# A change to a kernel

A Trainium2 kernel in Tile. Each change is traced through the code before it is run; then its result is given, and at the end why.

## The inputs

From the reference program:

~~~python
D_MODEL = 1024
BATCH = 1
SEQ = 1024
DEPTH = 1
HEAD_DIM = 64
ROPE_THETA = 10000.0
EPS = 1e-6
ATTN_SCALE = HEAD_DIM ** -0.5
Q_BLOCK = 128
DSA_HEADS = 8
DSA_Q_RANK = 256
DSA_KV_RANK = 128
IDX_HEADS = 8
IDX_DIM = 64
IDX_SCALE = IDX_HEADS ** -0.5 * IDX_DIM ** -0.5
DSA_TOPK_MAX = 256
NSA_HEADS = 8
NSA_KV_HEADS = 2
NSA_GROUP = NSA_HEADS // NSA_KV_HEADS
CMP_BLOCK = 32
CMP_STRIDE = 16
SLC_BLOCK = 64
SLC_COUNT = 16
WINDOW = 512
FORCE_BONUS = 1e4
MIX_WIDTH = DSA_HEADS * HEAD_DIM + NSA_HEADS * HEAD_DIM
IN_SIZES = (DSA_Q_RANK, DSA_KV_RANK, IDX_DIM, IDX_HEADS,
            NSA_HEADS * HEAD_DIM, 3 * 2 * NSA_KV_HEADS * HEAD_DIM, NSA_HEADS * 3)
IN_WIDTH = sum(IN_SIZES)
MEM_LEN = 256
XATTN_HEADS = 4
XATTN_HEAD_DIM = 128
D_FF = 4 * D_MODEL
kernel_name = "hybrid_dsa_nsa_memory_block"
~~~

The reference program's inputs, by name, type and shape:

~~~text
x: float32 [1, 1024, 1024]
mem: float32 [1, 256, 1024]
norm1_g: float32 [1, 1024]
w_in: float32 [1, 1024, 1760]
dsa_cq_g: float32 [1, 256]
dsa_ckv_g: float32 [1, 128]
w_dsa_uq: float32 [1, 256, 512]
w_dsa_ukv: float32 [1, 128, 128]
w_idx_q: float32 [1, 256, 512]
idx_k_ln_g: float32 [1, 64]
idx_k_ln_b: float32 [1, 64]
dsa_qn_g: float32 [1, 64]
dsa_kn_g: float32 [1, 64]
nsa_cmp_pe: float32 [1, 2, 32, 64]
w_nsa_cmp: float32 [1, 2, 32, 64, 64]
nsa_qn_g: float32 [1, 64]
nsa_kn_g: float32 [1, 3, 64]
w_out: float32 [1, 1024, 1024]
norm2_g: float32 [1, 1024]
mem_norm_g: float32 [1, 1024]
w_xq: float32 [1, 1024, 512]
w_xk: float32 [1, 1024, 512]
w_xv: float32 [1, 1024, 512]
xq_norm_g: float32 [1, 128]
xk_norm_g: float32 [1, 128]
w_xo: float32 [1, 512, 1024]
norm3_g: float32 [1, 1024]
w_ff_in: float32 [1, 1024, 4096]
w_ff_out: float32 [1, 4096, 1024]
~~~

## The kernel

This version passes the check below. Parts that the changes do not touch are left out, as marked.

~~~python
import math
from contextlib import ExitStack
import numpy as np
import concourse.bass as bass
import concourse.tile as tile
from concourse import mybir
F32 = mybir.dt.float32
F32R = mybir.dt.float32r
BF16 = mybir.dt.bfloat16
U32 = mybir.dt.uint32
I32 = mybir.dt.int32
I16 = mybir.dt.int16
U16 = mybir.dt.uint16
AF = mybir.ActivationFunctionType
ALU = mybir.AluOpType
AX = mybir.AxisListType
PSUM = bass.MemoryType.PSUM
DRAM = bass.MemoryType.DRAM
P = 128
L = 1024
DM = 1024
NT = L // P
BLOCKS = ((0, 2), (2, 3), (5, 3))
EPS = 1e-6
NEG = -1e30
TOPK = 256
IDX_SCALE = 8 ** -0.5 * 64 ** -0.5
XSCALE = 128 ** -0.5
NCMP = 63
KG = 2
NS = 8
RINGS = {
    "p1": {"x4": 4, "relu": 2, "wraw": 3, "whi": 5, "wlo": 4, "c8": 2, "c4": 2, "kraw": 8, "pc": 2},
    "dn": {"x4": 2, "b4": 3, "h": 8, "relu": 2, "wraw": 3, "whi": 6, "wlo": 5},
    "d2": {"x4": 2, "b4": 3, "h": 8, "relu": 2, "wraw": 3, "whi": 6, "wlo": 6},
}
PSUMS = {"p1": {"D": 4, "M": 4}, "main": {"S": 2, "PT": 2, "PV": 1, "D": 2, "M": 1}}
TAGS = {"p1": ("D", "M"), "dn": ("D", "M"), "d2": ("S", "PT")}
PLAN_HEAD = ("ag", "av")
PLAN_MAIN = ("ag",)
PLAN_TAIL = ("ag", "av", "ag")
SLC, WIN, DSA, IDX = 0, 2, 4, 5
_INS = ["x", "mem", "norm1_g", "w_in", "dsa_cq_g", "dsa_ckv_g", "w_dsa_uq", "w_dsa_ukv", "w_idx_q", "idx_k_ln_g",
        "idx_k_ln_b", "dsa_qn_g", "dsa_kn_g", "nsa_cmp_pe", "w_nsa_cmp", "nsa_qn_g", "nsa_kn_g", "w_out", "norm2_g",
        "mem_norm_g", "w_xq", "w_xk", "w_xv", "xq_norm_g", "xk_norm_g", "w_xo", "norm3_g", "w_ff_in", "w_ff_out"]
def shape_constants():
# ... lines 47 to 57 left out
    window[:, :128] = np.where(i[None, :] > i[:, None], 0.0, NEG)
    tt = np.arange(L).reshape(NT, P)
    n = np.arange(64)
    cm = np.where((n[None, None, :] * 16 + 31 <= tt[:, :, None]) & (n < NCMP), 0.0, NEG).astype(np.float32)
    return {
        "c_ident": np.eye(P, dtype=np.float32),
        "c_cos": np.ascontiguousarray(c2.reshape(NT, P, 64).transpose(1, 0, 2)),
        "c_sin": np.ascontiguousarray(s2.reshape(NT, P, 64).transpose(1, 0, 2)),
        "c_ccos": np.concatenate([c2[end], c2[end]], 0),
        "c_csin": np.concatenate([s2[end], s2[end]], 0),
        "c_causal": causal,
        "c_window": window,
        "c_cmask": np.ascontiguousarray(cm.transpose(1, 0, 2)),
    }
TC_ARGS = {"schedule_with_timeline_sim": True}
T_ATT = (40.0, 170.0, 260.0)
T_MEM, T_DENSE, SPLIT1, HEAD = 25.0, 110.0, 200.0, 80.0
def drain(gen):
    for _ in gen:
        pass
def merge(a, b):
    (ga, ta), (gb, tb) = a, b
    da = db = 0.0
    la = lb = True
    while la or lb:
        if la and (not lb or da * tb <= db * ta):
            w = next(ga, None)
            la = w is not None
            da += w or 0.0
        else:
            w = next(gb, None)
            lb = w is not None
            db += w or 0.0
def chain(*gens):
    for x in gens:
        yield from x
def alternate(*streams):
    streams = list(streams)
    i = 0
    while streams:
        i %= len(streams)
        w = next(streams[i], None)
        if w is None:
            streams.pop(i)
        else:
            i += 1
            yield w
def take(gen, amount):
    done = 0.0
    while done < amount:
        w = next(gen, None)
        if w is None:
            return
        done += w
        yield w
def build(nc, tc, I, C, out):
    v, s, g, te = nc.vector, nc.scalar, nc.gpsimd, nc.tensor
    ctx = ExitStack()
    W = {n: I[n][0] for n in I}
    cst = ctx.enter_context(tc.tile_pool(name="cst", bufs=1))
    dr = ctx.enter_context(tc.tile_pool(name="dr", bufs=1, space=DRAM))
    psum = {"pool": None, "n": None}
    at_pool = tc.tile_pool(name="at", bufs=1, side="right", reuse_waits="tile")
    at = at_pool.__enter__()
    p1_pool, p1_psum = tc.tile_pool(name="p1", bufs=1, reuse_waits="tile"), tc.tile_pool(name="ps1", bufs=1, space=PSUM)
    p1 = p1_pool.__enter__()
    psum.update(pool=p1_psum.__enter__(), n=PSUMS["p1"])
    def pst(tag, shape):
        return psum["pool"].tile(shape, F32, tag=tag, name="ps" + tag, bufs=psum["n"][tag])
    def ring(pool, tag, shape, dt=F32):
        n = RINGS[pool.name if isinstance(pool.name, str) else "dn"][tag]
        return pool.tile(shape, dt, tag=tag, name=tag, bufs=n)
    def row(ap):
        return ap[None, :]
    def const(name, shape, pool=cst):
        t = pool.tile(shape, F32, tag=name, name=name)
        nc.sync.dma_start(t, C[name])
        return t
    def const16(name, shape):
        t = at.tile(shape, BF16, tag=name, name=name)
        f = ring(p1, "x4", shape)
        nc.sync.dma_start(f, C[name])
        v.tensor_copy(t, f)
        return t
    def bcast(name, src, w):
        t = cst.tile([P, w], F32, tag=name, name=name)
        nc.sync.dma_start(t, src.to_broadcast([P, w]))
        return t
    def swap(x):
        return halves(x)[..., ::-1, :]
    def halves(x):
        if len(x.shape) == 2:
            return x.rearrange("p (j i) -> p j i", j=2)
        return x.rearrange("p h (j i) -> p h j i", j=2)
    def mm(o, a, b, start, stop):
        te.matmul(o, a, b, start=start, stop=stop)
    def small(pool, tag, w, dt=F32, bufs=2, p=P):
        return pool.tile([p, w], dt, tag=tag, name=tag, bufs=bufs)
    ident = const("c_ident", [P, P])
    mhalf = cst.tile([P, 1], F32, tag="mhalf", name="mhalf")
    v.memset(mhalf, -0.5)
    def rsqrt_of(pool, ss, n, w, tag):
        ms = small(pool, tag + "ms", w)
        v.tensor_scalar(ms, ss, 1.0 / n, EPS, op0=ALU.mult, op1=ALU.add)
        r = small(pool, tag + "r", w)
        g.tensor_tensor(r, ms, mhalf[:, 0:1].to_broadcast([P, w]), op=ALU.pow)
        return r
    def split_ps(src, hi, lo):
        s.activation(hi, src, AF.Copy)
        v.tensor_tensor(lo, src, hi, op=ALU.subtract)
    plan = {"i": 0, "w": PLAN_MAIN}
    def split_w(raw, hi, lo):
        h, l = plan["w"][plan["i"] % len(plan["w"])]
        plan["i"] += 1
        if h == "a":
            s.activation(hi, raw, AF.Copy)
        elif h == "v":
            v.tensor_copy(hi, raw)
        else:
            g.tensor_scalar(hi, raw, 1.0, 1.0, op0=ALU.mult, op1=ALU.mult)
        (v if l == "v" else g).tensor_tensor(lo, raw, hi, op=ALU.subtract)
    def load_w(pool, shape, *srcs):
        raw = ring(pool, "wraw", shape)
        for dst, src in srcs:
            nc.sync.dma_start(dst(raw), src)
        hi, lo = ring(pool, "whi", shape, F32R), ring(pool, "wlo", shape, F32R)
        split_w(raw, hi, lo)
        return hi, lo
    def to_T(pool, x_t, hi, lo, nk):
        for c in range(0, nk, 4):
            m = min(4, nk - c)
            pt = pst(TAGS[pool.name][1], [P, m, P])
            for j in range(m):
                te.transpose(pt[:, j, :], x_t[:, (c + j) * P:(c + j + 1) * P], ident)
            split_ps(pt, hi[:, c:c + m, :], lo[:, c:c + m, :])
    def norm_T(pool, x_t, gb, hi, lo):
        ss = small(pool, "nss", 1)
        xn = ring(pool, "x4", [P, DM])
        s.activation(xn, x_t, AF.Square, accum_out=ss)
        r = rsqrt_of(pool, ss, DM, 1, "n")
        v.scalar_tensor_tensor(xn, x_t, r[:, 0:1], gb, op0=ALU.mult, op1=ALU.mult)
        to_T(pool, xn, hi, lo, DM // P)
    def gemm(pool, xhi, xlo, nk, nt, wsrc, chunks, consume):
        for ci, parts in enumerate(chunks):
            w = sum(n for _, n in parts)
# ... lines 203 to 222 left out
    def xT(pool, nt):
        xh = pool.tile([P, DM // P, nt * P], F32R, tag="xh", name="xh")
        xl = pool.tile([P, DM // P, nt * P], F32R, tag="xl", name="xl")
        return (xh, xl, lambda t, k: xh[:, k, t * P:(t + 1) * P], lambda t, k: xl[:, k, t * P:(t + 1) * P],
                lambda t: (xh[:, :, t * P:(t + 1) * P], xl[:, :, t * P:(t + 1) * P]))
    def gain(pool, src, tag="x4"):
        gb = ring(pool, tag, [P, DM])
        nc.sync.dma_start(gb, row(src).to_broadcast([P, DM]))
        return gb
    cos = const("c_cos", [P, NT, 64], at)
    sin = const("c_sin", [P, NT, 64], at)
    qg = at.tile([P, 3, 64], F32, tag="qg", name="qg")
# ... lines 235 to 237 left out
    qgs = at.tile([P, 3, 64], F32, tag="qgs", name="qgs")
# ... lines 239 to 242 left out
    cmask = const16("c_cmask", [P, NT, 64])
    qraw = [[[dr.tile([P, 4, 256], F32, tag=f"q{k}{t}{c}", name=f"q{k}{t}{c}") for c in range(2)] for t in range(2)]
            for k in range(3)]
    oT_dr = [[dr.tile([P, P], F32, tag=f"o{t}{c}", name=f"o{t}{c}") for c in range(8)] for t in range(NT)]
    KX = [[dr.tile([P, 2, 256], F32R, tag=f"KX{a}{c}", name=f"KX{a}{c}") for c in range(2)] for a in range(2)]
    VX = [[dr.tile([P, 2, 256], F32R, tag=f"VX{a}{c}", name=f"VX{a}{c}") for c in range(2)] for a in range(2)]
    xo_dr = [dr.tile([P, 512], F32, tag=f"xo{t}", name=f"xo{t}") for t in range(NT)]
    def project(pool, pe, st):
# ... lines 251 to 261 left out
        KT = []
# ... lines 263 to 276 left out
        def stage_q(k, c, t, pt):
            if t % 4 == 0:
                qst[:] = [ring(pool, "x4", [P, 4, 256])]
            s.activation(qst[0][:, t % 4, :], pt, AF.Copy)
            if t % 4 == 3:
                nc.sync.dma_start(qraw[k][t // 4][c], qst[0])
        def consume(ci, t, pt):
            T = t0 + t
# ... lines 285 to 316 left out
            if ci in (5, 6):
                b = ci - 5
                V = st["V"][b]
                s.activation(kraw[t][:, 2 * b:2 * b + 2, :], pt[:, :128].rearrange("p (a d) -> p a d", d=64), AF.Copy)
                split_ps(pt[:, 128:256].rearrange("p (a d) -> p a d", d=64), V[:, T, :, 0, :], V[:, T, :, 1, :])
        def w_in(chunks, first):
            return gemm(pool, xhf, xlf, DM // P, nt, W["w_in"], chunks,
                        lambda ci, t, pt: consume(ci + first, t, pt))
# ... lines 325 to 330 left out
        def consume_kv(ci, t, pt):
            s.activation(kraw[t][:, DSA, :], pt[:, :64], AF.Copy)
            split_ps(pt[:, 64:128], st["Vd"][:, t0 + t, 0, :], st["Vd"][:, t0 + t, 1, :])
        yield from gemm(pool, lambda t, k: ckv[0][:, t, :], lambda t, k: ckv[1][:, t, :], 1, nt,
                        W["w_dsa_ukv"], [[(0, 128)]], consume_kv)
        def k_prep():
            for t in range(nt):
                T = t0 + t
# ... lines 339 to 366 left out
    def compress(pool, KT, pe, st, ctab):
        nm = NT * 8
        wc = W["w_nsa_cmp"].rearrange("k l d e -> k d l e")
        for kv in range(2):
# ... lines 371 to 393 left out
            cT = small(pool, "cT", P, p=64).rearrange("p (a n) -> p a n", a=2)
            s.activation(cT, cp[0:64], AF.Identity, bias=cb[:, 1:2])
            c1 = ring(pool, "relu", [P, 2, nm])[0:64]
            s.activation(c1, cp[64:128], AF.Copy)
            v.tensor_tensor(cT[:, :, 0:nm - 1], cT[:, :, 0:nm - 1], c1[:, :, 1:nm], op=ALU.add)
            p2 = pst("M", [P, P])
            if kv == 0:
                te.transpose(p2[:, 0:64], cT.rearrange("p a n -> p (a n)"), ident[0:64, 0:64])
                ta = ring(pool, "relu", [P, 6, 64])
                ss = small(pool, "kcss", 1)
                s.activation(ta[:, 0, :], p2[:, 0:64], AF.Copy)
                s.activation(ta[:, 1, :], p2[:, 0:64], AF.Square, accum_out=ss)
                r = rsqrt_of(pool, ss, 64, 1, "kc")
                v.tensor_tensor(ta[:, 1, :], ta[:, 0, :], ctab[:, 0, :], op=ALU.mult)
                v.tensor_tensor(halves(ta[:, 2, :]), swap(ta[:, 0, :]), halves(ctab[:, 1, :]), op=ALU.mult)
                v.tensor_tensor(ta[:, 1, :], ta[:, 1, :], ta[:, 2, :], op=ALU.add)
                kcd = ta[:, 4:6, :]
                v.tensor_scalar(kcd, ta[:, 1:2, :].to_broadcast([P, 2, 64]), r[:, 0:1], None, op0=ALU.mult)
                p3 = pst("M", [P, 2, 64])
                te.transpose(p3.rearrange("p a n -> p (a n)"), kcd.rearrange("p a n -> p (a n)"), ident)
                Kc = st["Kc"]
                s.activation(Kc, p3, AF.Copy)
                v.tensor_tensor(Kc[64:128], p3[64:128], Kc[64:128], op=ALU.subtract)
            else:
                Vc = st["Vc"]
                for gg in range(2):
                    te.transpose(p2[0:64, gg * 64:(gg + 1) * 64], cT[:, gg, :], ident[0:64, 0:64])
                split_ps(p2[0:64, :].rearrange("p (a d) -> p a d", a=2), Vc[:, :, 0, :], Vc[:, :, 1, :])
            yield 1.0
    def q_prep(aw, t, kind, hg):
        q = small(aw, "qin", 256).rearrange("p (h d) -> p h d", d=64)
        nc.sync.dma_start(q, qraw[kind][t // 4][hg][:, t % 4, :].rearrange("p (h d) -> p h d", d=64))
        ta = small(aw, "qta", 256, bufs=1).rearrange("p (h d) -> p h d", d=64)
        tb = small(aw, "qtb", 256, bufs=1).rearrange("p (h d) -> p h d", d=64)
        scl = None
        if kind == 2:
            A, B = cos[:, t, :], sin[:, t, :]
        else:
            tab = small(aw, "qtab", 128).rearrange("p (a d) -> p a d", d=64)
            g.tensor_tensor(tab[:, 0, :], cos[:, t, :], qg[:, kind, :], op=ALU.mult)
            g.tensor_tensor(tab[:, 1, :], sin[:, t, :], qgs[:, kind, :], op=ALU.mult)
            A, B = tab[:, 0, :], tab[:, 1, :]
            s.activation(ta, q, AF.Square)
            ss = small(aw, "qss", 4)
            v.tensor_reduce(ss, ta, axis=AX.X, op=ALU.add)
            r = rsqrt_of(aw, ss, 64, 4, "q")
            scl = small(aw, "qscl", 8, bufs=3).rearrange("p (a h) -> p a h", a=2)
            v.tensor_scalar(scl[:, 0, :], r, 0.125, None, op0=ALU.mult)
            v.tensor_scalar(scl[:, 1, :], r, -0.125, None, op0=ALU.mult)
        g.tensor_tensor(ta, q, A[:, None, :].to_broadcast([P, 4, 64]), op=ALU.mult)
        v.tensor_tensor(halves(tb), swap(q), halves(B)[:, None, :, :].to_broadcast([P, 4, 2, 32]), op=ALU.mult)
        qd = small(aw, "qd", 512, bufs=1).rearrange("p (h b d) -> p h b d", h=4, b=2)
        v.tensor_tensor(qd, ta[:, :, None, :].to_broadcast([P, 4, 2, 64]),
                        tb[:, :, None, :].to_broadcast([P, 4, 2, 64]), op=ALU.add)
        qh = aw.tile([P, 4, P], F32R, tag="qh", name="qh", bufs=2)
        ql = aw.tile([P, 4, P], F32R, tag="ql", name="ql", bufs=2)
        p2 = pst("PT", [P, 4, P])
        for h in range(4):
            te.transpose(p2[:, h, :], qd[:, h, :, :].rearrange("p b d -> p (b d)"), ident)
        split_ps(p2, qh, ql)
        return qh, ql, scl
    def chunks_of(n):
        if n <= 4:
            return [(0, n)]
        a = (n + 1) // 2
        return [(0, a), (a, n - a)]
    def index_mask(aw, st, t):
        Wd = (t + 1) * P
        acc = small(aw, "isc", L, bufs=1)
        for hg in range(2):
            qh, ql, _ = q_prep(aw, t, 2, hg)
            for h in range(4):
                for c, n in chunks_of(t + 1):
                    sp = pst("S", [P, n * P])
                    mv = st["K"][:, IDX, c * P:(c + n) * P]
                    mm(sp, qh[:, h, :], mv, True, False)
                    mm(sp, ql[:, h, :], mv, False, True)
                    r = small(aw, "ph", 512)
                    s.activation(r[:, :n * P], sp, AF.Relu)
                    dst = acc[:, c * P:(c + n) * P]
                    w = st["wi"][:, t, hg * 4 + h:hg * 4 + h + 1]
                    if hg == 0 and h == 0:
                        v.tensor_scalar(dst, r[:, :n * P], w, None, op0=ALU.mult)
                    else:
                        v.scalar_tensor_tensor(dst, r[:, :n * P], w, dst, op0=ALU.mult, op1=ALU.add)
                yield 0.15 * (t + 1)
        sc = acc[:, :Wd]
        v.tensor_tensor(acc[:, t * P:Wd], acc[:, t * P:Wd], causal[:, 384:512], op=ALU.add)
        bits = sc.bitcast(I16).rearrange("p (n b) -> p n b", b=2)
        mask = small(aw, "dmask", L, BF16)[:, :Wd]
        sgn = mask.bitcast(I16)
# ... lines 485 to 491 left out
        v.memset(th, 32768.0)
        for half, src in enumerate((hi, lo)):
            c = th[:, half:half + 1]
            if half == 1:
                v.tensor_scalar(mask, hi, th[:, 0:1], None, op0=ALU.is_gt, op1=ALU.add, accum_out=cnt)
                v.tensor_tensor(goal, goal, cnt, op=ALU.subtract)
                v.scalar_tensor_tensor(lo, hi, th[:, 0:1], lo, op0=ALU.is_equal, op1=ALU.mult)
            for b in range(15, -1, -1):
                v.tensor_scalar(mask, src, c, None, op0=ALU.is_ge, op1=ALU.add, accum_out=cnt)
                v.tensor_scalar(ok, cnt, goal[:, 0:1], float(1 << b), op0=ALU.is_ge, op1=ALU.mult)
                v.scalar_tensor_tensor(c, ok, 0.5 * (1 << b) * (1 if b else 0) - (1 << b), c, op0=ALU.add, op1=ALU.add)
                yield 0.1
        ti = small(aw, "tki", 2, U32)
        tm, tb = small(aw, "tkm", 1, I32), small(aw, "tkb", 1, U32)
        v.tensor_copy(ti, th)
        v.scalar_tensor_tensor(tb, ti[:, 0:1], 16, ti[:, 1:2], op0=ALU.logical_shift_left, op1=ALU.bitwise_or)
        v.tensor_scalar(tm, tb.bitcast(I32), 31, None, op0=ALU.arith_shift_right)
        v.tensor_scalar(tm, tm, -1, -2147483648, op0=ALU.bitwise_xor, op1=ALU.bitwise_or)
        v.tensor_tensor(tb, tb, tm.bitcast(U32), op=ALU.bitwise_xor)
        thf = tb.bitcast(F32)
        eq = hi.bitcast(BF16)
        v.tensor_scalar(mask, sc, thf, None, op0=ALU.is_gt, op1=ALU.add, accum_out=cnt)
        v.tensor_scalar(cnt, cnt, -1.0, float(TOPK), op0=ALU.mult, op1=ALU.add)
        v.tensor_scalar(eq, sc, thf, None, op0=ALU.is_equal)
        v.tensor_tensor_scan(sc, eq, eq, 0.0, op0=ALU.add, op1=ALU.bypass)
        v.scalar_tensor_tensor(eq, sc, cnt[:, 0:1], eq, op0=ALU.is_le, op1=ALU.mult)
        v.tensor_tensor(mask, mask, eq, op=ALU.add)
        v.tensor_scalar(mask, mask, 1.0, -NEG, op0=ALU.subtract, op1=ALU.mult)
        st["dm"][t] = mask
        yield 0.1
    def scores(aw, qh, ql, scl, K, kt0, nk, mask, ginv):
        ch = chunks_of(nk)
        nc_ = len(ch)
        sums = small(aw, "sums", 4).rearrange("p (h c) -> p h c", h=2)[:, :, :nc_]
        Ss = []
        for hh in range(2):
            row_ = []
            mx = small(aw, "mx", 2, bufs=4)
            for i, (c, n) in enumerate(ch):
                sp = pst("S", [P, n * P])
                mv = K(kt0 + c, kt0 + c + n)
                mm(sp, qh[hh], mv, True, False)
                mm(sp, ql[hh], mv, False, True)
                dst = small(aw, "S", 512, bufs=NS)[:, :n * P]
                m = mask(c, n)
                if m is None:
                    v.tensor_scalar(dst, sp, 1.0, None, op0=ALU.mult, op1=ALU.max, accum_out=mx[:, i:i + 1])
                else:
                    v.tensor_tensor_reduce(out=dst, in0=sp, in1=m, scale=1.0, scalar=-3e38,
                                           op0=ALU.add, op1=ALU.max, accum_out=mx[:, i:i + 1])
                row_.append((c, n, dst))
            nb = small(aw, "nb", 1, bufs=4)
            if nc_ == 2:
                v.scalar_tensor_tensor(nb, mx[:, 0:1], mx[:, 1:2], scl[1][hh], op0=ALU.max, op1=ALU.mult)
            else:
                v.tensor_tensor(nb, mx[:, 0:1], scl[1][hh], op=ALU.mult)
            for i, (c, n, Sv) in enumerate(row_):
                s.activation(Sv, Sv, AF.Exp, bias=nb[:, 0:1], scale=scl[0][hh], accum_out=sums[:, hh, i:i + 1])
            Ss.append(row_)
        tot = sums[:, :, 0]
        if nc_ == 2:
            tot = small(aw, "tot", 2)
            v.tensor_tensor(tot, sums[:, :, 0], sums[:, :, 1], op=ALU.add)
        rs = inverse(aw, tot, 2, ginv)
        for i in range(nc_):
            for hh in range(2):
                Sv = Ss[hh][i][2]
                g.tensor_scalar(Sv, Sv, rs[:, hh:hh + 1], 1.0, op0=ALU.mult, op1=ALU.mult)
        return Ss
    def inverse(aw, sums, n, ginv):
        rs = small(aw, "rs", n)
        if ginv is None:
            v.tensor_scalar(rs, sums, 1e-30, None, op0=ALU.max)
        else:
            v.scalar_tensor_tensor(rs, sums, 1e-30, ginv, op0=ALU.max, op1=ALU.mult)
        v.reciprocal(rs, rs)
        return rs
    def values(aw, pv, Ss, V, kt0, nk, first, last):
        for (c, n, S0), (_, _, S1) in zip(*Ss):
            for k in range(0, n, 2):
                kn = min(2, n - k)
                p2 = pst("PT", [P, kn, 2, P])
                for j in range(kn):
                    for hh, S in enumerate((S0, S1)):
                        te.transpose(p2[:, j, hh, :], S[:, (k + j) * P:(k + j + 1) * P], ident)
                ph = aw.tile([P, 2, 2, P], F32R, tag="ph", name="ph", bufs=2)[:, :kn]
                pl = aw.tile([P, 2, 2, P], F32R, tag="pl", name="pl", bufs=2)[:, :kn]
                split_ps(p2, ph, pl)
                for j in range(kn):
                    kt = c + k + j
                    vv = V(kt0 + kt)
                    mm(pv, vv, ph[:, j], first and kt == 0, False)
                    mm(pv, vv, pl[:, j], False, last and kt == nk - 1)
    def finish(aw, t, c, pv):
        tmp = small(aw, "otmp", 256, p=64, bufs=1).rearrange("p (h q) -> p h q", h=2)
        s.activation(tmp, pv[64:128], AF.Copy)
        oc = small(aw, "oc", P)
        for hh in range(2):
            v.tensor_tensor(oc[hh * 64:hh * 64 + 64], pv[0:64, hh, :], tmp[:, hh, :], op=ALU.add)
        nc.sync.dma_start(oT_dr[t][c], oc)
    def pair(qh, ql, scl, p):
        i = 2 * p
        return ([qh[:, i + a, :] for a in range(2)], [ql[:, i + a, :] for a in range(2)],
                [[scl[:, b, i + a:i + a + 1] for a in range(2)] for b in range(2)])
    def causal_mask(t):
        return lambda c, n: causal[:, 512 - n * P:] if c + n == t + 1 else None
    def ginv_of(st, t, h0, n, br):
        return st["gi"][:, t, :].rearrange("p (h b) -> p h b", b=3)[:, h0:h0 + n, br]
    def nsa(aw, st, t):
        kt0 = max(0, t - 4)
        def win_mask(c, n):
            if kt0 + c + n == t + 1:
                return causal[:, 512 - n * P:]
            return window[:, :n * P] if c == 0 and t >= 4 else None
        for hg in range(2):
            qh, ql, scl = q_prep(aw, t, 1, hg)
            vc = st["Vc"][:, hg, :, :].rearrange("p l d -> p (l d)")
            for p in range(2):
                a = pair(qh, ql, scl, p)
                hs = slice(2 * p, 2 * p + 2)
                sp = pst("S", [P, 2, 64])
                for h in range(2):
                    mm(sp[:, h, :], a[0][h], st["Kc"][:, hg, :], True, False)
                    mm(sp[:, h, :], a[1][h], st["Kc"][:, hg, :], False, True)
                S = small(aw, "cS", P).rearrange("p (h n) -> p h n", h=2)
                v.tensor_tensor(S, sp, cmask[:, t, None, :].to_broadcast([P, 2, 64]), op=ALU.add)
                mx = small(aw, "cmx", 2)
                v.tensor_reduce(mx, S, axis=AX.X, op=ALU.max)
                v.scalar_tensor_tensor(mx, mx, -1e29, scl[:, 1, hs], op0=ALU.max, op1=ALU.mult)
                sums = small(aw, "csum", 2)
                for h in range(2):
                    s.activation(S[:, h, :], S[:, h, :], AF.Exp, bias=mx[:, h:h + 1],
                                 scale=a[2][0][h], accum_out=sums[:, h:h + 1])
                rs = inverse(aw, sums, 2, ginv_of(st, t, hg * 4 + 2 * p, 2, 0))
                g.tensor_tensor(S, S, rs[:, :, None].to_broadcast([P, 2, 64]), op=ALU.mult)
                p2 = pst("PT", [64, 2, P])
                for h in range(2):
                    te.transpose(p2[:, h, :], S[:, h, :], ident)
                ph = aw.tile([P, 2, P], F32R, tag="ph", name="cph", bufs=2)[0:64]
                pl = aw.tile([P, 2, P], F32R, tag="pl", name="cpl", bufs=2)[0:64]
                split_ps(p2, ph, pl)
                pv = pst("PV", [P, 2, P])
                mm(pv, vc, ph, True, False)
                mm(pv, vc, pl, False, False)
                yield 1.2
                for b, (kt, mk) in enumerate(((0, causal_mask(t)), (kt0, win_mask))):
                    nk = t + 1 - kt
                    Ss = scores(aw, *a, lambda c, e: st["K"][:, 2 * b + hg, c * P:e * P], kt, nk, mk,
                                ginv_of(st, t, hg * 4 + 2 * p, 2, b + 1))
                    yield 0.25 * nk
                    values(aw, pv, Ss, lambda k: st["V"][b][:, k, hg, :, :].rearrange("p l d -> p (l d)"),
                           kt, nk, False, b == 1)
                    yield 0.45 * nk
                finish(aw, t, 4 + hg * 2 + p, pv)
    def dsa(aw, st, t):
        mk = causal_mask(t)
        if t >= 2:
            mk = lambda c, n: st["dm"][t][:, c * P:(c + n) * P]
        for hg in range(2):
            qh, ql, scl = q_prep(aw, t, 0, hg)
            yield 1.0
            for p in range(2):
                pv = pst("PV", [P, 2, P])
                Ss = scores(aw, *pair(qh, ql, scl, p), lambda c, e: st["K"][:, DSA, c * P:e * P], 0, t + 1, mk, None)
                yield 0.25 * (t + 1)
                values(aw, pv, Ss, lambda k: st["Vd"][:, k, :, :].rearrange("p l d -> p (l d)"), 0, t + 1, True, True)
                finish(aw, t, hg * 2 + p, pv)
                yield 0.45 * (t + 1)
    def attention(aw, st, tiles):
        ready = tiles[-1] + 1
        for t in tiles:
            main = [nsa(aw, st, t)] + ([dsa(aw, st, t)] if t < 2 or t in st["dm"] else [])
            nxt = [index_mask(aw, st, u) for u in (t, t + 1) if 2 <= u < ready and u not in st["ix"]]
            st["ix"].update(u for u in (t, t + 1) if u < ready)
            yield from alternate(chain(*main), chain(*nxt))
            if len(main) == 1:
                yield from dsa(aw, st, t)
    def memory(pool):
        gbm = gain(pool, W["mem_norm_g"])
        xkg = ring(pool, "h", [P, P])
        nc.sync.dma_start(xkg, row(W["xk_norm_g"]).to_broadcast([P, P]))
        xh, xl, xhf, xlf, xt_of = xT(pool, 2)
        for t in range(2):
            x_t = ring(pool, "b4", [P, DM])
            nc.sync.dma_start(x_t, I["mem"][0, t * P:(t + 1) * P, :])
            norm_T(pool, x_t, gbm, *xt_of(t))
            yield 1.0
        def consume_v(ci, t, pt):
            hl = ring(pool, "h", [P, 2, 256], F32R)
            split_ps(pt, hl[:, 0, :], hl[:, 1, :])
            for a in range(2):
                g.dma_start(VX[a][ci][:, t, :], hl[:, a, :])
        def consume_k(ci, t, pt):
            raw = ring(pool, "relu", [P, 2, P])
            s.activation(raw, pt.rearrange("p (h d) -> p h d", d=P), AF.Copy)
            sq = ring(pool, "relu", [P, 2, P])
            s.activation(sq, raw, AF.Square)
            ss = small(pool, "xkss", 2)
            v.tensor_reduce(ss, sq, axis=AX.X, op=ALU.add)
            r = rsqrt_of(pool, ss, P, 2, "xk")
            for h in range(2):
                v.scalar_tensor_tensor(raw[:, h, :], raw[:, h, :], r[:, h:h + 1], xkg, op0=ALU.mult, op1=ALU.mult)
            hl = ring(pool, "h", [P, 2, 2, P], F32R)
            to_T(pool, raw.rearrange("p h d -> p (h d)"), hl[:, 0], hl[:, 1], 2)
            for a in range(2):
                g.dma_start(KX[a][ci][:, :, t * P:(t + 1) * P], hl[:, a])
        for name, consume in (("w_xk", consume_k), ("w_xv", consume_v)):
            yield from gemm(pool, xhf, xlf, DM // P, 2, W[name], [[(0, 256)], [(256, 256)]], consume)
    def dense(pool, blk):
        t0, nt = BLOCKS[blk]
        xh, xl, xhf, xlf, xt_of = xT(pool, nt)
        for t in range(nt):
            o = ring(pool, "x4", [P, 8, P])
            for c in range(8):
                nc.sync.dma_start(o[:, c, :], oT_dr[t0 + t][c])
            hi, lo = xt_of(t)
            g.tensor_scalar(hi, o, 1.0, 1.0, op0=ALU.mult, op1=ALU.mult)
            v.tensor_tensor(lo, o, hi, op=ALU.subtract)
        x2 = [ring(pool, "b4", [P, DM]) for t in range(nt)]
        for t in range(nt):
            nc.sync.dma_start(x2[t], I["x"][0, (t0 + t) * P:(t0 + t + 1) * P, :])
        def add_to(ci, t, pt):
            dst = x2[t][:, ci * 256:(ci + 1) * 256]
            v.tensor_tensor(dst, pt, dst, op=ALU.add)
        four = [[(c * 256, 256)] for c in range(4)]
        yield from gemm(pool, xhf, xlf, 8, nt, W["w_out"], four, add_to)
        gb2 = gain(pool, W["norm2_g"])
        for t in range(nt):
# ... lines 720 to 782 left out
        for f4 in range(8):
# ... lines 784 to 807 left out
            for c in range(4):
                gr = []
                for k0 in range(0, 4, KG):
                    r0 = (f4 * 4 + k0) * P
                    hi, lo = load_w(pool, [P, KG, 256], (lambda r: r, W["w_ff_out"][r0:r0 + KG * P, c * 256:(c + 1) * 256]
                                                         .rearrange("(k p) n -> p k n", p=P)))
                    gr += [(hi[:, k, :], lo[:, k, :]) for k in range(KG)]
                for t in range(nt):
                    pt = pst(TAGS[pool.name][0], [P, 256])
                    ts_ = slice(t * P, (t + 1) * P)
                    for f in range(4):
                        hh, hl = hs[f]
                        wh, wl = gr[f]
                        mm(pt, hh[:, ts_], wh, f == 0, False)
                        mm(pt, hh[:, ts_], wl, False, False)
                        mm(pt, hl[:, ts_], wh, False, f == 3)
                    add_to(c, t, pt)
                    if f4 == 7:
# ... lines 826 to 828 left out
    def pe_stack():
        pe = at.tile([P, 2, 32], F32R, tag="pe", name="pe")
        pe2 = ring(p1, "relu", [P, 2, 2, 64])
        for j in range(2):
            nc.sync.dma_start(pe2[0:32, :, j, :], W["nsa_cmp_pe"].rearrange("k l d -> l k d"))
        pp = pst("M", [P, 2, 32])
        for kv in range(2):
            te.transpose(pp[:, kv, :], pe2[0:32, kv, :, :].rearrange("p a d -> p (a d)"), ident[0:32, 0:32])
        s.activation(pe, pp, AF.Copy)
        v.tensor_tensor(pe[64:128], pp[64:128], pe[64:128], op=ALU.subtract)
        return pe
    st = {
        "K": at.tile([P, 6, L], F32R, tag="K", name="K"),
        "V": [at.tile([P, NT, 2, 2, 64], F32R, tag=f"V{b}", name=f"V{b}") for b in range(2)],
        "Vd": at.tile([P, NT, 2, 64], F32R, tag="Vd", name="Vd"),
        "Kc": at.tile([P, 2, 64], F32R, tag="Kc", name="Kc"),
        "Vc": at.tile([64, 2, 2, 64], F32R, tag="Vc", name="Vc"),
        "wi": at.tile([P, NT, 8], F32, tag="wi", name="wi"),
        "gi": at.tile([P, NT, 24], F32, tag="gi", name="gi"),
        "dm": {},
        "ix": set(),
    }
    pe = pe_stack()
    plan["w"] = PLAN_HEAD
    drain(project(p1, pe, st))
    plan["w"] = PLAN_MAIN
    p1_psum.__exit__(None, None, None)
    p1_pool.__exit__(None, None, None)
    psum.update(pool=ctx.enter_context(tc.tile_pool(name="ps", bufs=1, reuse_waits="tile", space=PSUM)), n=PSUMS["main"])
    aw_pool = tc.tile_pool(name="aw", bufs=1, side="right", reuse_waits="tile")
    dn_pool = tc.tile_pool(name="dn", bufs=1, reuse_waits="tile")
    dn = dn_pool.__enter__()
    aw = aw_pool.__enter__()
    d = [dense(dn, 0), dense(dn, 1)]
    merge((attention(aw, st, range(0, 2)), T_ATT[0]), (memory(dn), T_MEM))
    merge((attention(aw, st, range(2, 5)), T_ATT[1]), (d[0], 2 * T_DENSE))
    merge((attention(aw, st, range(5, 8)), T_ATT[2]), (take(d[1], SPLIT1), SPLIT1))
    aw_pool.__exit__(None, None, None)
    at_pool.__exit__(None, None, None)
    d2_pool = tc.tile_pool(name="d2", bufs=1, side="right", reuse_waits="tile")
    plan["w"] = PLAN_TAIL
    last = dense(d2_pool.__enter__(), 2)
    merge((d[1], 3 * T_DENSE - SPLIT1), (take(last, HEAD), HEAD))
    dn_pool.__exit__(None, None, None)
    drain(last)
    d2_pool.__exit__(None, None, None)
    ctx.close()
def kernel(**inputs):
    import concourse.bacc as bacc
    from concourse.bass_utils import run_bass_kernel_spmd
    nc = bacc.Bacc("TRN2", target_bir_lowering=False, num_devices=1)
    arrays, I, C = {}, {}, {}
    for name in _INS:
        a = np.ascontiguousarray(inputs[name])
        arrays[f"in_{name}_dram"] = a
        I[name] = nc.dram_tensor(f"in_{name}_dram", a.shape, mybir.dt.from_np(a.dtype), kind="ExternalInput").ap()
    for name, a in shape_constants().items():
        a = np.ascontiguousarray(a)
        arrays[f"in_{name}_dram"] = a
        C[name] = nc.dram_tensor(f"in_{name}_dram", a.shape, mybir.dt.from_np(a.dtype), kind="ExternalInput").ap()
    out = nc.dram_tensor("out_0_dram", (1, L, DM), F32, kind="ExternalOutput").ap()
    with tile.TileContext(nc, **TC_ARGS) as tc:
        build(nc, tc, I, C, out)
    r = run_bass_kernel_spmd(nc, [arrays], core_ids=[0])
    return r.results[0]["out_0_dram"]
~~~

## The check

Each version is built for the chip and then run in the instruction-level simulator with its race detector on. The run must end, and the outputs must be finite and agree with the reference within bounds. A version can fail by a data race, a semaphore race, a deadlock, NaN or inf, wrong values, a read of memory that it has not written, or a refusal by the build. The simulator fills memory that was never written with NaN and refuses most reads of bytes that still belong to an earlier tile. Tile gives a tile its slot at its first write; tiles of one tag take their slots in the order in which the code first writes them, while other ready work may be reordered; a deadlock over slots is found when the kernel is built.

## Change 1, to the kernel above

~~~diff
--- before.py
+++ after.py
@@ -31,7 +31,7 @@
 NS = 8
 RINGS = {
     "p1": {"x4": 4, "relu": 2, "wraw": 3, "whi": 5, "wlo": 4, "c8": 2, "c4": 2, "kraw": 8, "pc": 2},
-    "dn": {"x4": 2, "b4": 3, "h": 8, "relu": 2, "wraw": 3, "whi": 6, "wlo": 5},
+    "dn": {"x4": 2, "b4": 3, "h": 8, "relu": 2, "wraw": 2, "whi": 4, "wlo": 4},
     "d2": {"x4": 2, "b4": 3, "h": 8, "relu": 2, "wraw": 3, "whi": 6, "wlo": 6},
 }
 PSUMS = {"p1": {"D": 4, "M": 4}, "main": {"S": 2, "PT": 2, "PV": 1, "D": 2, "M": 1}}
@@ -75,8 +75,7 @@
 def drain(gen):
     for _ in gen:
         pass
-def merge(a, b):
-    (ga, ta), (gb, tb) = a, b
+def beside(ga, ta, gb, tb):
     da = db = 0.0
     la = lb = True
     while la or lb:
@@ -88,6 +87,10 @@
             w = next(gb, None)
             lb = w is not None
             db += w or 0.0
+        if w is not None:
+            yield w
+def merge(a, b):
+    drain(beside(*a, *b))
 def chain(*gens):
     for x in gens:
         yield from x
@@ -445,8 +448,9 @@
         qd = small(aw, "qd", 512, bufs=1).rearrange("p (h b d) -> p h b d", h=4, b=2)
         v.tensor_tensor(qd, ta[:, :, None, :].to_broadcast([P, 4, 2, 64]),
                         tb[:, :, None, :].to_broadcast([P, 4, 2, 64]), op=ALU.add)
-        qh = aw.tile([P, 4, P], F32R, tag="qh", name="qh", bufs=2)
-        ql = aw.tile([P, 4, P], F32R, tag="ql", name="ql", bufs=2)
+        own = ("iqh", "iql", 1) if kind == 2 else ("qh", "ql", 2)
+        qh = aw.tile([P, 4, P], F32R, tag=own[0], name=own[0], bufs=own[2])
+        ql = aw.tile([P, 4, P], F32R, tag=own[1], name=own[1], bufs=own[2])
         p2 = pst("PT", [P, 4, P])
         for h in range(4):
             te.transpose(p2[:, h, :], qd[:, h, :, :].rearrange("p b d -> p (b d)"), ident)
@@ -468,7 +472,7 @@
                     mv = st["K"][:, IDX, c * P:(c + n) * P]
                     mm(sp, qh[:, h, :], mv, True, False)
                     mm(sp, ql[:, h, :], mv, False, True)
-                    r = small(aw, "ph", 512)
+                    r = small(aw, "ir", 512)
                     s.activation(r[:, :n * P], sp, AF.Relu)
                     dst = acc[:, c * P:(c + n) * P]
                     w = st["wi"][:, t, hg * 4 + h:hg * 4 + h + 1]
@@ -583,7 +587,7 @@
                     mm(pv, vv, ph[:, j], first and kt == 0, False)
                     mm(pv, vv, pl[:, j], False, last and kt == nk - 1)
     def finish(aw, t, c, pv):
-        tmp = small(aw, "otmp", 256, p=64, bufs=1).rearrange("p (h q) -> p h q", h=2)
+        tmp = small(aw, "qtb", 256, bufs=1)[0:64].rearrange("p (h q) -> p h q", h=2)
         s.activation(tmp, pv[64:128], AF.Copy)
         oc = small(aw, "oc", P)
         for hh in range(2):
@@ -603,69 +607,119 @@
             if kt0 + c + n == t + 1:
                 return causal[:, 512 - n * P:]
             return window[:, :n * P] if c == 0 and t >= 4 else None
+        def cmp_scores(q, hg, p):
+            a = pair(*q, p)
+            hs = slice(2 * p, 2 * p + 2)
+            sp = pst("S", [P, 2, 64])
+            for h in range(2):
+                mm(sp[:, h, :], a[0][h], st["Kc"][:, hg, :], True, False)
+                mm(sp[:, h, :], a[1][h], st["Kc"][:, hg, :], False, True)
+            S = small(aw, "cS", P).rearrange("p (h n) -> p h n", h=2)
+            v.tensor_tensor(S, sp, cmask[:, t, None, :].to_broadcast([P, 2, 64]), op=ALU.add)
+            mx = small(aw, "cmx", 2)
+            v.tensor_reduce(mx, S, axis=AX.X, op=ALU.max)
+            v.scalar_tensor_tensor(mx, mx, -1e29, q[2][:, 1, hs], op0=ALU.max, op1=ALU.mult)
+            sums = small(aw, "csum", 2)
+            for h in range(2):
+                s.activation(S[:, h, :], S[:, h, :], AF.Exp, bias=mx[:, h:h + 1],
+                             scale=a[2][0][h], accum_out=sums[:, h:h + 1])
+            rs = inverse(aw, sums, 2, ginv_of(st, t, hg * 4 + 2 * p, 2, 0))
+            g.tensor_tensor(S, S, rs[:, :, None].to_broadcast([P, 2, 64]), op=ALU.mult)
+            return S
+        def cmp_values(pv, hg, S):
+            p2 = pst("PT", [64, 2, P])
+            for h in range(2):
+                te.transpose(p2[:, h, :], S[:, h, :], ident)
+            ph = aw.tile([P, 2, P], F32R, tag="ph", name="cph", bufs=2)[0:64]
+            pl = aw.tile([P, 2, P], F32R, tag="pl", name="cpl", bufs=2)[0:64]
+            split_ps(p2, ph, pl)
+            vc = st["Vc"][:, hg, :, :].rearrange("p l d -> p (l d)")
+            mm(pv, vc, ph, True, False)
+            mm(pv, vc, pl, False, False)
         for hg in range(2):
-            qh, ql, scl = q_prep(aw, t, 1, hg)
-            vc = st["Vc"][:, hg, :, :].rearrange("p l d -> p (l d)")
+            units = []
             for p in range(2):
-                a = pair(qh, ql, scl, p)
-                hs = slice(2 * p, 2 * p + 2)
-                sp = pst("S", [P, 2, 64])
-                for h in range(2):
-                    mm(sp[:, h, :], a[0][h], st["Kc"][:, hg, :], True, False)
-                    mm(sp[:, h, :], a[1][h], st["Kc"][:, hg, :], False, True)
-                S = small(aw, "cS", P).rearrange("p (h n) -> p h n", h=2)
-                v.tensor_tensor(S, sp, cmask[:, t, None, :].to_broadcast([P, 2, 64]), op=ALU.add)
-                mx = small(aw, "cmx", 2)
-                v.tensor_reduce(mx, S, axis=AX.X, op=ALU.max)
-                v.scalar_tensor_tensor(mx, mx, -1e29, scl[:, 1, hs], op0=ALU.max, op1=ALU.mult)
-                sums = small(aw, "csum", 2)
-                for h in range(2):
-                    s.activation(S[:, h, :], S[:, h, :], AF.Exp, bias=mx[:, h:h + 1],
-                                 scale=a[2][0][h], accum_out=sums[:, h:h + 1])
-                rs = inverse(aw, sums, 2, ginv_of(st, t, hg * 4 + 2 * p, 2, 0))
-                g.tensor_tensor(S, S, rs[:, :, None].to_broadcast([P, 2, 64]), op=ALU.mult)
-                p2 = pst("PT", [64, 2, P])
-                for h in range(2):
-                    te.transpose(p2[:, h, :], S[:, h, :], ident)
-                ph = aw.tile([P, 2, P], F32R, tag="ph", name="cph", bufs=2)[0:64]
-                pl = aw.tile([P, 2, P], F32R, tag="pl", name="cpl", bufs=2)[0:64]
-                split_ps(p2, ph, pl)
-                pv = pst("PV", [P, 2, P])
-                mm(pv, vc, ph, True, False)
-                mm(pv, vc, pl, False, False)
-                yield 1.2
+                acc = []
+                def start(S, acc=acc, hg=hg):
+                    acc.append(pst("PV", [P, 2, P]))
+                    cmp_values(acc[0], hg, S)
+                units.append((0.3, lambda q, hg=hg, p=p: cmp_scores(q, hg, p), 0.9, start))
                 for b, (kt, mk) in enumerate(((0, causal_mask(t)), (kt0, win_mask))):
                     nk = t + 1 - kt
-                    Ss = scores(aw, *a, lambda c, e: st["K"][:, 2 * b + hg, c * P:e * P], kt, nk, mk,
-                                ginv_of(st, t, hg * 4 + 2 * p, 2, b + 1))
-                    yield 0.25 * nk
-                    values(aw, pv, Ss, lambda k: st["V"][b][:, k, hg, :, :].rearrange("p l d -> p (l d)"),
-                           kt, nk, False, b == 1)
-                    yield 0.45 * nk
-                finish(aw, t, 4 + hg * 2 + p, pv)
+                    def sc(q, b=b, kt=kt, mk=mk, nk=nk, hg=hg, p=p):
+                        return scores(aw, *pair(*q, p), lambda c, e: st["K"][:, 2 * b + hg, c * P:e * P], kt, nk, mk,
+                                      ginv_of(st, t, hg * 4 + 2 * p, 2, b + 1))
+                    def va(Ss, b=b, kt=kt, nk=nk, hg=hg, p=p, acc=acc):
+                        values(aw, acc[0], Ss, lambda k: st["V"][b][:, k, hg, :, :].rearrange("p l d -> p (l d)"),
+                               kt, nk, False, b == 1)
+                        if b == 1:
+                            finish(aw, t, 4 + hg * 2 + p, acc[0])
+                    units.append((0.25 * nk, sc, 0.45 * nk, va))
+            yield (lambda hg=hg: q_prep(aw, t, 1, hg)), units
     def dsa(aw, st, t):
-        mk = causal_mask(t)
-        if t >= 2:
-            mk = lambda c, n: st["dm"][t][:, c * P:(c + n) * P]
         for hg in range(2):
-            qh, ql, scl = q_prep(aw, t, 0, hg)
-            yield 1.0
+            units = []
             for p in range(2):
-                pv = pst("PV", [P, 2, P])
-                Ss = scores(aw, *pair(qh, ql, scl, p), lambda c, e: st["K"][:, DSA, c * P:e * P], 0, t + 1, mk, None)
-                yield 0.25 * (t + 1)
-                values(aw, pv, Ss, lambda k: st["Vd"][:, k, :, :].rearrange("p l d -> p (l d)"), 0, t + 1, True, True)
-                finish(aw, t, hg * 2 + p, pv)
-                yield 0.45 * (t + 1)
-    def attention(aw, st, tiles):
-        ready = tiles[-1] + 1
-        for t in tiles:
-            main = [nsa(aw, st, t)] + ([dsa(aw, st, t)] if t < 2 or t in st["dm"] else [])
-            nxt = [index_mask(aw, st, u) for u in (t, t + 1) if 2 <= u < ready and u not in st["ix"]]
-            st["ix"].update(u for u in (t, t + 1) if u < ready)
-            yield from alternate(chain(*main), chain(*nxt))
-            if len(main) == 1:
-                yield from dsa(aw, st, t)
+                def sc(q, p=p):
+                    mk = causal_mask(t)
+                    if t >= 2:
+                        mk = lambda c, n: st["dm"][t][:, c * P:(c + n) * P]
+                    return scores(aw, *pair(*q, p), lambda c, e: st["K"][:, DSA, c * P:e * P], 0, t + 1, mk, None)
+                def va(Ss, hg=hg, p=p):
+                    pv = pst("PV", [P, 2, P])
+                    values(aw, pv, Ss, lambda k: st["Vd"][:, k, :, :].rearrange("p l d -> p (l d)"), 0, t + 1, True, True)
+                    finish(aw, t, hg * 2 + p, pv)
+                units.append((0.25 * (t + 1), sc, 0.45 * (t + 1), va))
+            yield (lambda hg=hg: q_prep(aw, t, 0, hg)), units
+    def attention(aw, st):
+        groups = [(t, x) for t in range(NT) for x in chain(nsa(aw, st, t), dsa(aw, st, t))]
+        q = groups[0][1][0]()
+        late = None
+        for i, (t, (_, units)) in enumerate(groups):
+            nq = None
+            for j, (ws, sc, wv, va) in enumerate(units):
+                Ss = sc(q)
+                done = t if late is None else late[3]
+                yield done, ws
+                if late is not None:
+                    late[1](late[2])
+                    yield done, late[0]
+                late = (wv, va, Ss, t)
+                if j == len(units) // 2 - 1 and i + 1 < len(groups):
+                    nq = groups[i + 1][1][0]()
+                    yield t, 0.7
+            q = nq
+        late[1](late[2])
+        yield NT, late[0]
+    def tile_work(t):
+        return 4 * (1.2 + 0.7 * (t + 1) + 0.7 * min(t + 1, 5)) + 4 * 0.7 * (t + 1) + 2.8
+    def attend(aw, st):
+        main = attention(aw, st)
+        held = []
+        def of_tile(t):
+            while True:
+                x = held.pop() if held else next(main, None)
+                if x is None:
+                    return
+                if x[0] > t:
+                    held.append(x)
+                    return
+                yield x[1]
+        for t in range(NT):
+            side = index_mask(aw, st, t + 1) if 2 <= t + 1 < NT else iter(())
+            for w in beside(of_tile(t), tile_work(t), side, 8 * 0.15 * (t + 2) + 3.4):
+                yield t, w
+        for x in main:
+            yield x
+    def until(gen, t, held):
+        while True:
+            x = held.pop() if held else next(gen, None)
+            if x is None:
+                return
+            if x[0] > t:
+                held.append(x)
+                return
+            yield x[1]
     def memory(pool):
         gbm = gain(pool, W["mem_norm_g"])
         xkg = ring(pool, "h", [P, P])
@@ -860,9 +914,10 @@
     dn = dn_pool.__enter__()
     aw = aw_pool.__enter__()
     d = [dense(dn, 0), dense(dn, 1)]
-    merge((attention(aw, st, range(0, 2)), T_ATT[0]), (memory(dn), T_MEM))
-    merge((attention(aw, st, range(2, 5)), T_ATT[1]), (d[0], 2 * T_DENSE))
-    merge((attention(aw, st, range(5, 8)), T_ATT[2]), (take(d[1], SPLIT1), SPLIT1))
+    att, held = attend(aw, st), []
+    merge((until(att, 1, held), T_ATT[0]), (memory(dn), T_MEM))
+    merge((until(att, 4, held), T_ATT[1]), (d[0], 2 * T_DENSE))
+    merge((until(att, NT, held), T_ATT[2]), (take(d[1], SPLIT1), SPLIT1))
     aw_pool.__exit__(None, None, None)
     at_pool.__exit__(None, None, None)
     d2_pool = tc.tile_pool(name="d2", bufs=1, side="right", reuse_waits="tile")
~~~

### Trace

1. The diff, in order.
 - `RINGS["dn"]`: wraw 3→2, whi 6→4, wlo 5→4.
 - `merge` becomes `drain(beside(*a, *b))`; `beside` yields each weight.
 - `q_prep`: kind 2 uses tags `iqh`/`iql` with one buffer each; other kinds keep `qh`/`ql` with two.
 - `index_mask`: `r` moves from tag `ph` to `ir`.
 - `finish`: `tmp` moves from `otmp` to rows 0:64 of a `qtb` tile.
 - `nsa`/`dsa` now yield a query closure and a list of units (score weight, `sc`, value weight, `va`).
 - `attention` runs scores one unit ahead of values; `attend`, `until` and `tile_work` drive it.
 - The three `merge` calls use one shared `att` and `held`.

2. Ring cuts in `dn`. Could a consumer need more live weight tiles than there are slots? In the printed feed-forward output loop, `for k0 in range(0, 4, KG)` with KG = 2 makes two `load_w` calls, so 2 whi and 2 wlo are live; the next `c` takes the other two. `raw` dies inside `load_w` after `split_w`, so wraw 2 suffices there. The body of `gemm` and part of `dense` are left out. What is printed is that `gemm(pool, xhf, xlf, DM // P, ...)` also runs in pool `p1`, whose wlo is 4, at the same depth of 8; one chunk there fits four lo tiles. Lines 720 to 782 and 784 to 807 could hold others, and nothing printed shows more than four. This stays a residual risk.

3. Space. New per partition: `iqh` 4·128·4 = 2048 bytes, `iql` 2048, `ir` 512·4·2 = 4096, total 8192. Removed: `otmp` 1024; from `dn`, with `load_w` shapes of [P, 2, 256] at 2048 bytes, one wraw, two whi and one wlo make 8192. The net is −1024 bytes on the printed shapes. `qh`/`ql` and `qtb` keep their sizes. The space does not grow.

4. `beside`. Each trip sets `w` from one side, adds `w or 0.0`, and yields only if `w is not None`; an exhausted side clears its flag, and both flags end the loop. `iter(())` ends on its first `next`. `merge` passes (gen, time, gen, time) in the parameter order, so old behaviour is kept.

5. Closures. Do late calls see stale loop variables? In `nsa`, `sc` binds `b, kt, mk, nk, hg, p` and `va` binds `b, kt, nk, hg, p, acc` as defaults, `start` binds `acc` and `hg`, and the inner lambdas read those bound parameters. `acc` is a fresh list per `p`. `t` is the generator's argument, fixed. The query lambda binds `hg`. Building `groups` emits no instruction.

6. Accumulator bank PV, one buffer. Values run in unit order because each trip calls `late[1](late[2])` once. For p = 0 that is `start` (PV allocated, `mm(pv, vc, ph, True, False)`), branch 0 with first=False, branch 1 with last=True, then `finish`. Next comes p = 1's `start`. The dsa `va` allocates, fills and finishes PV inside one call. At a boundary, dsa's first `sc` precedes the last nsa `va`, but `sc` takes only `S` banks. No second PV tile is written before the first has been read by `finish`. Both matmul operands and accumulate flags match the old sequence, so the group is started once.

7. SBUF score ring, tag `S`, NS = 8. At t = 7 a unit has chunks (0,4),(4,4) for two heads: 4 tiles. Unit u takes slots 0–3, unit u+1 takes 4–7, then `va(u)` reads 0–3, then unit u+2 takes 0–3. The reads are emitted before the reuse. Would a unit between break it? A compression unit uses `cS` (2 buffers), one per three units, and adds nothing to `S`. At t = 0 a unit takes two tiles. Eight slots cover every pair of neighbours.

8. Query buffers. During group i, at j = 2 of 6 (nsa) or j = 0 of 2 (dsa), `groups[i + 1][1][0]()` writes the second `qh`. That slot belonged to group i−1, whose every `sc` was emitted earlier; `va` reads no query. `qscl` has 3 buffers for two live groups. For the index side, one `iqh` holds hg = 0 across four yields, and hg = 1's `q_prep` comes after the last of its matmuls. Separate tags mean an index tile does not compete with the main stream's two live groups for a `qh` or `ql` slot.

9. `qtb` shared by `tb` and `tmp`. Either use is created and fully read within one call without a yield, so interleaving cannot place a second tile between write and read. `finish` writes rows 0:64 by ScalarE from PSUM and reads `tmp[:, hh, :]` on those rows; no unwritten row is read. The one-slot wait always points to earlier code. `ir` tiles likewise die within one step.

10. Masks. `st["dm"][t]` is read inside `sc`, at call time. `attend` runs `index_mask(t + 1)` beside tile t, and `beside` exhausts both: t = 1 makes mask 2, t = 6 makes mask 7. Could the main stream run ahead into dsa of t+1? The first unit of tile t+1 yields `done` = t after scores and again after the late values; the second unit's scores then yield t+1, and `of_tile` stores it and returns. Only the query preparation of the first group and the compression and branch-0 scores have run ahead, and none of them reads `dm`. `dmask` has two buffers by `small`'s default: mask t+2 reuses mask t's slot after all dsa scores of tile t were emitted.

11. Outputs to DRAM. `d[0]` reads `oT_dr` of tiles 0 and 1. `until(att, 1, held)` ends on the first item tagged 2, which arises only after `beside` for t = 1 is exhausted. Tile 1's last `finish` ran before the item yielded with 1. The same holds for tile 4 before `d[1]`. At the end, `late[1](late[2])` runs before `yield NT`; `of_tile(7)` stores that item, whose instructions already exist, so only a weight is lost. All stores precede the pool exit and `last`.

12. Lock over slots. Is there a wait from an earlier tile to a later one? Steps 6 to 10 show each slot's last use emitted before its next tile's first write: PV, `S`, `qh`, `iqh`, `qtb`, `dmask`. PSUM tags remain S 2, PT 2, PV 1, D 2, M 1, eight banks, and PT tiles are drained by `split_ps` in the same call. No cycle is seen.

13. Weighing. No fault is found. The riskiest new access is the scores of the next unit while the previous unit's four `S` tiles still wait; NS = 8 against 4 + 4 and the order of `sc` before `late[1](late[2])` close it. The remaining doubt is the smaller `dn` rings against unprinted parts of `dense` and `gemm`. The forecast is that the version passes.

Verdict before the run: it passes the check (chance of passing: 80 in 100).

### Result

The version passed the check.

## Why change 1 passed

A near version produced NaN or inf:

~~~text
NonfiniteError: o13_120 has 16384 nan elements, 100%
~~~

From that version to this one:

~~~diff
--- before.py
+++ after.py
@@ -680,9 +680,10 @@
             for j, (ws, sc, wv, va) in enumerate(units):
                 Ss = sc(q)
-                yield t, ws
+                done = t if late is None else late[3]
+                yield done, ws
                 if late is not None:
                     late[1](late[2])
-                    yield t, late[0]
-                late = (wv, va, Ss)
+                    yield done, late[0]
+                late = (wv, va, Ss, t)
                 if j == len(units) // 2 - 1 and i + 1 < len(groups):
                     nq = groups[i + 1][1][0]()
~~~

`attention` runs values one unit behind scores, so tile 1's last unit is still pending when tile 2's first `sc(q)` is issued. The rule comes from the code: `of_tile` and `until` stop at the first item whose tag exceeds their tile, and `dense(dn, 0)`, which reads tiles 0 and 1 from `oT_dr`, starts after that.

The passing version takes `done = t if late is None else late[3]`. The score step that runs ahead, and the value step after it, therefore both carry tag 1, and `late[1](late[2])` with its `finish` is emitted before any item tagged 2 appears.

The near version yields `t, ws`, that is 2, between the score and the pending values. `of_tile(1)` holds that item, and `until(att, 1, held)` then stops too. In the second `merge` the first attention step only pops the held weight; `d[0]` goes next and emits its reads of tile 1 ahead of the pending `va`. The missing store is `finish(aw, t, hg * 2 + p, pv)` with t = 1, hg = 1, p = 1, so c = 3, which is `o13`. The message names that tile: 16384 elements are 128 × 128, all of it unwritten.

On a chip. No chip run of this version is shown, and a pass in the simulator leaves that open.

The trace in hindsight. The forecast was right. Step 11 decided it: an item tagged 2 reaches `until` only after tile 1's last `finish` has been emitted, and step 10 traced the `done` tags of a tile's first two units. The near run fails at exactly that boundary. Its closing choice of riskiest access, the `S` ring with 4 + 4 against 8 slots, recounts correctly, but the near run points to the tag instead. Step 2 rested partly on left-out lines of `gemm` and `dense`; the pass settles that the smaller `dn` rings build and run in the checker.

To carry over. When a generator is changed to run its last step late, check that the tag or boundary a consumer stops on belongs to the delayed work, and that the delayed store is emitted before the reader of that DRAM tile.
